# Transformer layer: gated convolution, local attention, feed-forward block and gated side input

A Trainium2 kernel in raw Bass, and a series of changes to it. Each change is traced through the code, then its result is given.

The kernel works through 2048 tokens in four chunks of 512, and each engine runs its own program inside one block, with a `Fori(0, CHUNKS)` loop on every engine but gpsimd, whose one loop runs over pairs of weight blocks. The sync engine streams 122 weight blocks per chunk into the two slots of `w_stage`; the scalar engine rounds each into `w_hi`, gpsimd subtracts to form `w_lo`, and the tensor engine sums three partial products in the eight PSUM banks. The vector engine does the norms, convolution taps, softmax statistics and residual additions, while the scalar engine does the activations and many of the PSUM reads. Many SBUF buffers lie over each other in one 22 KiB region and the PSUM banks change roles during a chunk. Semaphores alone order the engines, with waits that count a fixed number of increments per chunk.

## The inputs

The reference program's inputs, by name, type and shape:

~~~text
x: float32 [1, 2048, 1024]
p: float32 [1, 1, 2048, 256]
positions: int32 [1, 2048]
g_pre_mix: float32 [1, 1024]
w_in: float32 [1, 1024, 3840]
conv_dw_w: float32 [1, 31, 512]
conv_dw_b: float32 [1, 512]
conv_ln_g: float32 [1, 512]
conv_ln_b: float32 [1, 512]
w_conv_out: float32 [1, 512, 1024]
attn_sinks: float32 [1, 8]
w_attn_out: float32 [1, 512, 1024]
w_out: float32 [1, 1024, 1024]
g_post_mix: float32 [1, 1024]
g_pre_ffn: float32 [1, 1024]
w_up: float32 [1, 1024, 5632]
ffn_dw_w: float32 [1, 3, 2816]
ffn_dw_b: float32 [1, 2816]
w_down: float32 [1, 2816, 1024]
g_post_ffn: float32 [1, 1024]
w_ple: float32 [1, 256, 1024]
w_ple_gate: float32 [1, 1024, 1024]
~~~

## The kernel

This version passes the check below. Parts that the changes do not touch are left out, as marked.

~~~python
from contextlib import ExitStack
import numpy as np
import concourse.bass as bass
from concourse import mybir
F32 = mybir.dt.float32
F32R = mybir.dt.float32r
I32 = mybir.dt.int32
ALU = mybir.AluOpType
ACT = mybir.ActivationFunctionType
AX = mybir.AxisListType
ds = bass.ds
P = 128
D = 1024
SEQ = 2048
T = 512
CHUNKS = SEQ // T
TT = T // P
KD_ = D // P
CONV = 512
NC = CONV // P
TAPS = 31
HALO = TAPS - 1
EARLY = 15
LATE = TAPS - EARLY
TAPS_A, TAPS_B = 6, 10
HEADS = 8
HD = 64
PAIRS = HEADS // 2
CH = 64
SUB = T // CH
FF = 2816
NF = FF // P
F1 = 16
F2 = NF - F1
PLE = 256
NP = PLE // P
EPS = 1e-6
SCALE = HD ** -0.5
SLOTS = 2
B_GLU = 0
B_QKV = B_GLU + 2 * NC
B_GA = B_QKV + PAIRS + 2
B_MRG = B_GA + KD_
B_WO = B_MRG + 2 * KD_
# ... lines 45 to 48 left out
B_WP = B_DN2 + F2 * KD_ // 8
B_PG = B_WP + NP * KD_ // 8
NB = B_PG + KD_
assert NB == 122 and all(b % 2 == 0 for b in (B_QKV, B_GA, B_MRG, B_WO, B_UP1, B_DN1, B_UP2, B_DN2, B_WP, B_PG, NB))
COLS = {}
def _col(name, n):
    COLS[name] = sum(w for _, w in COLS.values()), n
# ... lines 56 to 59 left out
NCOL = sum(w for _, w in COLS.values())
N_X, N_LN, N_POST, N_PRE, N_PF = range(5)
NORMS = 5
Q_LN, Q_POST, Q_PRE, Q_PF = 0, NC, NC + KD_, NC + 2 * KD_
NQ = NC + 3 * KD_
TWO_PI = 2 * np.pi
# ... lines 66 to 68 left out
MAGIC = 1.5 * 2 ** 23
PI_IN = 3.1415925
def build_kernel(nc, x, p, positions, weights, columns, identity, out):
    with ExitStack() as ctx:
        top = [(nc.sbuf_base + 63) // 64 * 64]
        def region(nbytes):
            at = top[0]
            top[0] += (nbytes + 63) // 64 * 64
            assert top[0] <= nc.sbuf_usable_end, top[0]
            return at
        def sb(name, shape, dt, at=None):
            n = 4 * int(np.prod(shape[1:]))
            return nc.alloc_sbuf_tensor_at(name, shape, dt, offset=region(n) if at is None else at)
        K = 1024
# ... lines 83 to 109 left out
        at = region(22 * K)
        junk = sb("junk", [P, D], F32, at + 8 * K)
        u_tmp = sb("u_tmp", [P, 2, T], F32, at + 4 * K)
        qT = sb("qT", [P, PAIRS, T], F32, at)
        cos_t = sb("cos_t", [P, T], F32, at + 8 * K)
        sin_t = sb("sin_t", [P, T], F32, at + 10 * K)
        angle = sb("angle", [P, T], F32, at + 14 * K)
        turns = sb("turns", [P, T], F32, at + 16 * K)
        trig = sb("trig", [P, 2, T], F32, at + 18 * K)
        glu_sg = sb("glu_sg", [P, 2, T], F32, at + 12 * K)
        rope_a = sb("rope_a", [P, 2, T], F32, at + 12 * K)
        rope_b = sb("rope_b", [P, 2, T], F32, at + 16 * K)
        prob = sb("prob", [P, 2, PAIRS, P], F32, at + 8 * K)
# ... lines 123 to 132 left out
        g_conv = sb("g_conv", [P, 2, T], F32, at + 4 * K + 64)
        g_act = sb("g_act", [P, 2, T], F32, at + 8 * K + 64)
        f_val = sb("f_val", [P, 2, T], F32, at + 12 * K + 64)
        f_tmp = sb("f_tmp", [P, 2, T], F32, at + 16 * K + 64)
        ple_sg = sb("ple_sg", [P, 2, T], F32, at)
        ple_t = sb("ple_t", [P, 2, T], F32, at + 4 * K)
        pos_i = sb("pos_i", [P, T], I32)
        ssum = sb("ssum", [P, T], F32)
        sq = sb("sq", [P, 2, T], F32)
        diag = sb("diag", [P, TT, P], F32)
        r_ffn = sb("r_ffn", [P, T], F32)
        ident = sb("ident", [P, P], F32)
        ones = sb("ones", [P, P], F32)
# ... lines 146 to 159 left out
        ps = ctx.enter_context(nc.psum_tensor("ps", [P, 8, T], F32))
        SMALL, BC = 6, 7
        XT_BANK = 2
        QK_BANK = 2, 3, 0, 1, 4
        V_BANK = 5
        GA_BANK = 2
        SC = 0
        PV = 6
        GB_BANK, CV_BANK, AT_BANK = (0, 2), (1, 3), (4, 5)
        WO_BANK = 0, 2, 6, 7, 1, 3, 4, 5
        DN1_BANK = 4
        DN2_BANK = 4, 5, 0, 1
        PLE_BANK = 2, 3, 4, 5, 0, 1, 2, 3
        PG_BANK = 4, 5, 0, 1, 2, 3, 4, 5
        OT_BANK = 6, 7, 0, 1
        def column(name, i=0):
            first, n = COLS[name]
            return col[:, ds(first + i, 1)] if not isinstance(i, int) else col[:, first + i:first + i + 1]
        def column_range(name):
            first, n = COLS[name]
            return col[:, first:first + n]
        def four(ap):
            return ap.rearrange("p (t n) -> p t n", t=TT)
        def sem(name):
            return ctx.enter_context(nc.semaphore(name))
# ... lines 185 to 216 left out
        SETUPS = 7
        block = ctx.enter_context(nc.Block())
        @block.sync
        def _(sp):
            sp.dma_start(col[:, :], columns).then_inc(const_loaded, 16)
            sp.dma_start(ident[:, :], identity).then_inc(const_loaded, 16)
            def load_x(token):
                sp.dma_start(x_rows[:, :, :], x[ds(token, T), :].rearrange("(t p) d -> p t d", p=P)).then_inc(x_loaded, 16)
            def load_positions(token):
                sp.dma_start(pos_i[:, :], positions[0:1, ds(token, T)].broadcast_to([P, T])).then_inc(pos_loaded, 16)
            load_x(0)
            load_positions(0)
            with sp.Fori(0, CHUNKS) as c:
                def load_blocks(first, count):
                    with sp.Fori(0, count // 2) as i:
                        for par in range(2):
                            sp.wait_ge(w_lo_ready, c * NB + 2 * i + (first + par + 1))
                            sp.dma_start(w_stage[:, par].rearrange("p k n -> p (k n)"),
                                         weights[2 * i + (first + par)]).then_inc(w_loaded[par], 16)
                load_blocks(0, B_UP1)
                sp.wait_ge(c_lo, c * NC + NC)
                sp.dma_start(p_rows[:, :, :], p[ds(c * T, T), :].rearrange("(t p) d -> p t d", p=P)).then_inc(p_loaded, 16)
                load_positions(((c + 1) & (CHUNKS - 1)) * T)
                load_blocks(B_UP1, NB - B_UP1)
                load_x(((c + 1) & (CHUNKS - 1)) * T)
        @block.gpsimd
        def _(pool):
            pool.sem_inc(w_lo_ready, SLOTS)
            with pool.Fori(0, CHUNKS * NB // 2) as i:
                for par in range(2):
                    pool.wait_ge(w_hi_ready, 2 * i + (par + 1))
                    nc.gpsimd.tensor_tensor(w_lo[:, par], w_stage[:, par], w_hi[:, par].bitcast(F32),
                                            ALU.subtract).then_inc(w_lo_ready, 1)
        @block.scalar
        def _(act):
# ... lines 252 to 255 left out
            act.sem_inc(d1_out, 2)
            act.sem_inc(ple_sig, 2)
            act.sem_inc(os_out, 4)
            act.wait_ge(const_loaded, 32)
            act.wait_ge(setup, SETUPS)
            def x_square(c, t):
                if t == 0:
                    act.wait_ge(x_loaded, c * 16 + 16)
                copy(junk[:, :], x_rows[:, t], ACT.Square, accum_out=x_ss[:, t:t + 1]).then_inc(x_squared, 1)
                act.wait_ge(x_squared, c * TT + t + 1)
            def root(src, count):
                copy(n_root[:, :], src, ACT.Sqrt, bias=column("eps"), scale=1.0 / count).then_inc(root_ready, 1)
            for t in range(TT):
                x_square(0, t)
            root(x_ss[:, :], D)
            with act.Fori(0, CHUNKS) as c:
                def split(half, par):
                    act.wait_ge(block_done, c * NB + 2 * half + (par + 1))
                    act.wait_ge(w_loaded[par], (c * (NB // 2) + half + 1) * 16)
                    copy(w_hi[:, par], w_stage[:, par], ACT.Copy).then_inc(w_hi_ready, 1)
                def split_block(b):
                    split(b // 2, b % 2)
                def done(b):
                    act.wait_ge(block_done, c * NB + b + (1 + SLOTS))
                def square(q, src, slot):
                    act.wait_ge(ss_added, c * NQ + q + 1)
                    copy(sq[:, slot], src, ACT.Square).then_inc(sq_ready, 1)
                split(0, 0)
                split(0, 1)
                def u_tiles(i):
                    for n in range(2):
                        act.wait_ge(ut_ready, c * KD_ + 2 * i + (n + 1))
                        copy(u_hi[:, 2 * i + n], u_tmp[:, n], ACT.Copy).then_inc(u_hi_ready, 1)
                with act.Fori(0, 2) as i:
                    u_tiles(i)
                split(B_GLU // 2 + 1, 0)
                u_tiles(2)
                split(B_GLU // 2 + 1, 1)
                u_tiles(3)
                split_block(B_GLU + 4)
                act.wait_ge(trig_ready, c * 2 + 1)
                copy(sin_t[:, :], trig[:, 0], ACT.Sin, scale=column("sin_sign")).then_inc(trig_done, 1)
                act.wait_ge(trig_ready, c * 2 + 2)
                copy(cos_t[:, :], trig[:, 1], ACT.Sin).then_inc(trig_done, 1)
                act.wait_ge(out_stored, c * (16 * KD_) + 16 * KD_)
                split_block(B_GLU + 5)
                for j in range(NC):
                    if j >= 2:
                        split(B_GLU // 2 + j + 1, 0)
                    done(B_GLU + max(2 * j + 1, 3))
                    act.wait_ge(glu_done, c * NC + j + 1)
                    copy(glu_sg[:, j % 2], ps[:, 2 * j + 1], ACT.Sigmoid).then_inc(glu_sig, 1)
# ... lines 308 to 320 left out
                def attend_q(i):
                    for s in range(2):
                        now = ds(2 * CH * i + CH * s, CH)
                        copy(q_diag[0:CH, s, :, 0:CH], qT[0:CH, :, now], ACT.Copy)
                        copy(q_diag[CH:P, s, :, CH:P], qT[CH:P, :, now], ACT.Copy).then_inc(q_diag_ready, 1)
                act.wait_ge(rope_done, (c + 1) * (PAIRS + 1))
                act.wait_ge(q_zeroed, c + 1)
# ... lines 328 to 331 left out
                copy(v_even[CH:P, 0], v_even[CH:P, TT], ACT.Copy)
                copy(v_odd[:, :, :], v_new, ACT.Copy).then_inc(v_step, 1)
                act.wait_ge(v_step, c + 1)
                copy(v_even[0:CH, 0:TT], v_new[0:CH], ACT.Copy)
                copy(v_even[CH:P, 1:TT + 1], v_new[CH:P], ACT.Copy).then_inc(v_ready, 1)
                def attend_exp(i):
                    for s in range(2):
                        act.wait_ge(sm_ready, c * SUB + 2 * i + (s + 1))
                        for a in range(PAIRS):
                            copy(prob[:, s, a], ps[:, SC + s, P * a:P * a + P], ACT.Exp, bias=s_neg[:, s, a:a + 1],
                                 scale=SCALE, accum_out=s_den[:, s, a:a + 1])
                        copy(s_sinke[:, s], s_sink[:, s], ACT.Exp).then_inc(exp_done, 1)
# ... lines 344 to 371 left out
                def gate_b_tile(i, n):
                    act.wait_ge(merged, c * KD_ + 2 * i + (n + 1))
                    copy(gate_b[:, n], ps[:, GB_BANK[n]], ACT.Sigmoid).then_inc(gate_b_ready, 1)
                def centred_square(j):
                    act.wait_ge(ln_centred, c * NC + j + 1)
                    square(Q_LN + j, conv_acc[:, j], j % 2)
# ... lines 378 to 397 left out
                def merge_y(i):
                    for n in range(2):
                        act.wait_ge(yt_ready, c * KD_ + 2 * i + (n + 1))
                        copy(y_hi[:, 2 * i + n], y_tmp[:, n], ACT.Copy).then_inc(y_hi_ready, 1)
# ... lines 402 to 416 left out
                def out_projection(j):
                    done(B_WO + max(j, 3))
                    square(Q_POST + j, ps[:, WO_BANK[j]], j % 2)
                    copy(acc[:, j], ps[:, WO_BANK[j]], ACT.Copy).then_inc(y2_out, 1)
# ... lines 421 to 437 left out
                def mid_tiles(i):
                    for n in range(2):
                        act.wait_ge(ss_added, c * NQ + Q_PRE + 2 * i + (n + 1))
                        act.wait_ge(h_mid, c * KD_ + 2 * i + (n + 1))
                        copy(y_hi[:, 2 * i + n], h[:, 2 * i + n], ACT.Identity, bias=0.0,
                             scale=column("g_pre_ffn", 2 * i + n)).then_inc(u2_hi, 1)
                        copy(sq[:, n], h[:, 2 * i + n], ACT.Square).then_inc(sq_ready, 1)
# ... lines 445 to 453 left out
                act.wait_ge(bc_ready, c * NORMS + N_PRE + 1)
                copy(r_ffn[:, :], ps[:, BC], ACT.Copy).then_inc(r_ffn_ready, 1)
                split_block(B_UP1 + 5)
                def up(i, n, first_block, first_tile, splits=True):
# ... lines 458 to 467 left out
                    act.wait_ge(ft_ready, item)
                    copy(f_hi[:, 2 * i + (first_tile % F1 + n)], f_tmp[:, n], ACT.Copy).then_inc(f_hi_ready, 1)
                up(0, 0, B_UP1, 0, splits=False)
                split_block(B_UP1 + 6)
# ... lines 472 to 478 left out
                with act.Fori(0, KD_ // 2) as i:
                    for n in range(2):
                        split(B_DN1 // 2 + 2 * i + (n + 1), 0)
                        split(B_DN1 // 2 + 2 * i + (n + 1), 1)
                        copy(acc[:, 2 * i + n], ps[:, DN1_BANK + n], ACT.Copy).then_inc(d1_out, 1)
                for k in range(NP):
                    act.wait_ge(pt_done, c * NP + k + 1)
                    copy(f_hi[:, F1 - NP + k], ps[:, PV + k], ACT.Copy).then_inc(p_hi, 1)
                with act.Fori(0, F2 // 2) as i:
                    for n in range(2):
                        up(i, n, B_UP2, F1)
                nxt = B_DN2
                for j in range(KD_):
# ... lines 492 to 495 left out
                    square(Q_PF + j, acc[:, j], j % 2)
                act.wait_ge(ssum_done, c * (NORMS - 1) + 4)
                root(ps[:, SMALL, 0:TT], D)
                for j in range(6):
                    if j == 0:
                        split(B_WP // 2 + 1, 0)
                    done(B_WP + j // 4)
                    copy(ple[:, j], ps[:, PLE_BANK[j]], ACT.Copy).then_inc(ple_out, 1)
                def h3_tiles(i):
                    for n in range(2):
                        act.wait_ge(h3_mid, c * KD_ + 2 * i + (n + 1))
                        copy(y_hi[:, 2 * i + n], h[:, 2 * i + n], ACT.Copy).then_inc(h3_hi, 1)
                h3_tiles(0)
                split(B_PG // 2, 1)
                h3_tiles(1)
                split(B_PG // 2 + 1, 0)
                h3_tiles(2)
                split(B_PG // 2 + 1, 1)
                h3_tiles(3)
                for j in range(6, KD_):
                    copy(ple[:, j], ps[:, PLE_BANK[j]], ACT.Copy).then_inc(ple_out, 1)
                def ple_gate(j):
                    done(B_PG + max(j, 3))
                    act.wait_ge(out_ready, c * KD_ + j + 1)
                    copy(ple_sg[:, j % 2], ps[:, PG_BANK[j]], ACT.Sigmoid).then_inc(ple_sig, 1)
                def out_rows(f):
                    act.wait_ge(ot_done, c * KD_ + f + 1)
                    copy(ple[:, f], ps[:, OT_BANK[f % 4]], ACT.Copy).then_inc(os_out, 1)
                    act.wait_ge(os_out, c * KD_ + f + 5)
                    act.dma_start(out[ds(c * T, T), P * f:P * f + P].rearrange("(t p) d -> p t d", p=P),
                                  four(ple[:, f])).then_inc(out_stored, 16)
# ... lines 527 to 535 left out
                out_rows(0)
                ple_gate(5)
                out_rows(1)
                ple_gate(6)
                out_rows(2)
                out_rows(3)
                x_square(c + 1, 0)
                x_square(c + 1, 1)
                ple_gate(7)
                out_rows(4)
                out_rows(5)
                x_square(c + 1, 2)
                x_square(c + 1, 3)
                root(x_ss[:, :], D)
                out_rows(6)
                out_rows(7)
            act.wait_ge(out_stored, (CHUNKS + 1) * 16 * KD_)
        @block.tensor
        def _(pe):
            pe.sem_inc(block_done, SLOTS)
            pe.wait_ge(const_loaded, 32)
            pe.wait_ge(setup, SETUPS)
            with pe.Fori(0, CHUNKS) as c:
                def ready(b):
                    pe.wait_ge(w_lo_ready, c * NB + b + (1 + SLOTS))
                def product(bank, par, kk, hi, lo, start, stop):
                    nc.tensor.matmul(bank, w_hi[:, par, kk], hi, start=start, stop=False)
                    nc.tensor.matmul(bank, w_hi[:, par, kk], lo, start=False, stop=False)
                    return nc.tensor.matmul(bank, w_lo[:, par, kk], hi, start=False, stop=stop)
                def full_block(b, par, bank, hi, lo, between=None):
                    ready(b)
                    for k in range(8):
                        if k == 4 and between is not None:
                            between()
                        last = product(ps[:, bank], par, k, hi[:, k], lo[:, k], k == 0, k == 7)
                    last.then_inc(block_done, 1)
                def four_by_tile(b, banks, hi, lo, hi_there, lo_there):
                    for k in range(8):
                        if k % 2 == 0:
                            ready(b + k // 2)
                        pe.wait_ge(hi_there, c * KD_ + (k + 1))
                        par, first = k // 2 % 2, k % 2 * 4
                        for o in range(4):
                            nc.tensor.matmul(ps[:, banks[o]], w_hi[:, par, first + o], hi[:, k], start=(k == 0), stop=False)
                            nc.tensor.matmul(ps[:, banks[o]], w_lo[:, par, first + o], hi[:, k], start=False, stop=False)
                        pe.wait_ge(lo_there, c * KD_ + (k + 1))
                        for o in range(4):
                            last = nc.tensor.matmul(ps[:, banks[o]], w_hi[:, par, first + o], lo[:, k], start=False,
                                                    stop=(k == 7))
                        if k % 2 == 1:
                            last.then_inc(block_done, 1)
                def token_sums(n, q_end):
                    pe.wait_ge(ss_added, c * NQ + (q_end + 2))
                    for t in range(TT):
                        last = nc.tensor.matmul(ps[:, SMALL, t:t + 1], ssum[:, P * t:P * t + P], ones[:, 0:1],
                                                start=True, stop=True)
                    last.then_inc(ssum_done, 1)
                def spread(n):
                    pe.wait_ge(diag_ready, c * NORMS + (n + 1))
                    nc.tensor.matmul(ps[:, BC], ones[:, :], diag[:, :, :].rearrange("p t n -> p (t n)"),
                                     start=True, stop=True).then_inc(bc_ready, 1)
                pe.wait_ge(x_loaded, c * 16 + 16)
                pe.wait_ge(ple_sig, c * KD_ + 2)
                for f in range(KD_):
                    if f >= 4:
                        pe.wait_ge(h_loaded, c * KD_ + f - 3)
                    for t in range(TT):
                        last = nc.tensor.transpose(ps[:, XT_BANK + f % 4, P * t:P * t + P], x_rows[:, t, P * f:P * f + P], ident[:, :])
                    last.then_inc(xt_done, 1)
                pe.wait_ge(os_out, c * KD_ + 4)
                spread(N_X)
                pe.wait_ge(h_loaded, c * KD_ + KD_)
                four_by_tile(B_GLU, (0, 1, 2, 3), u_hi, u_lo, u_hi_ready, u_ready)
                for b in range(4, 8):
# ... lines 610 to 623 left out
                def scores(i):
                    for s in range(2):
                        pe.wait_ge(q_diag_ready, c * SUB + 2 * i + (s + 1))
                        for a in range(PAIRS):
                            lhs = q_diag[:, s, a]
# ... lines 629 to 638 left out
                def attend(i, more):
# ... lines 640 to 645 left out
                    for s in range(2):
                        pe.wait_ge(pn_ready, c * SUB + 2 * i + (s + 1))
                        pe.wait_ge(ao_lo, c * SUB + 2 * i + (s + 1))
                        for a in range(PAIRS):
                            last = nc.tensor.transpose(ps[:, PV + s, P * a:P * a + P], prob[:, s, a], ident[:, :])
# ... lines 651 to 653 left out
                    for s in range(2):
                        pe.wait_ge(pt_ready, c * SUB + 2 * i + (s + 1))
                        pe.wait_ge(v_cur_ready, c * SUB + 2 * i + (s + 1))
                        for a in range(PAIRS):
                            last = nc.tensor.matmul(ps[:, PV + s, P * a:P * a + P],
# ... lines 659 to 665 left out
                def attention_outs(i, b, par):
                    ready(b)
                    for n in range(2):
                        pe.wait_ge(merged, c * KD_ + 2 * i + (n + 1))
                        for k in range(NC):
                            last = product(ps[:, AT_BANK[n]], par, NC * n + k, ca_hi[:, NC + k], ca_lo[:, NC + k],
                                           k == 0, k == NC - 1)
                    last.then_inc(block_done, 1)
                def conv_outs(i, b, par):
                    ready(b)
                    pe.wait_ge(merged, c * KD_ + 2 * i + 2)
                    for k in range(NC):
                        pe.wait_ge(c_lo, c * NC + (k + 1))
                        for n in range(2):
                            last = product(ps[:, CV_BANK[n]], par, 2 * k + n, ca_hi[:, k], ca_lo[:, k], k == 0, k == NC - 1)
                    last.then_inc(block_done, 1)
                def conv_mean():
                    pe.wait_ge(ao_lo, c * SUB + (SUB + 2))
                    pe.wait_ge(ln_summed, c * (NC - 1) + NC - 1)
                    nc.tensor.matmul(ps[:, BC], ones[:, :], ssum[:, :], start=True, stop=True).then_inc(mean_ready, 1)
# ... lines 686 to 689 left out
                token_sums(N_LN, Q_LN + NC)
                pe.wait_ge(gate_b_ready, c * KD_ + 1)
                full_block(B_MRG + 3, 1, GB_BANK[0], u_hi, u_lo, between=lambda: spread(N_LN))
                conv_outs(0, B_MRG + 4, 0)
                pe.wait_ge(gate_b_ready, c * KD_ + 2)
                full_block(B_MRG + 5, 1, GB_BANK[1], u_hi, u_lo)
                attention_outs(1, B_MRG + 6, 0)
                conv_outs(1, B_MRG + 7, 1)
                with pe.Fori(2, KD_ // 2) as i:
                    for n in range(2):
                        pe.wait_ge(gate_b_ready, c * KD_ + 2 * i + (n - 1))
                        full_block(B_MRG + 4 * i + n, n, GB_BANK[n], u_hi, u_lo)
                    attention_outs(i, B_MRG + 4 * i + 2, 0)
                    conv_outs(i, B_MRG + 4 * i + 3, 1)
                pe.wait_ge(gate_b_ready, c * KD_ + KD_)
                four_by_tile(B_WO, WO_BANK[0:4], y_hi, y_lo, y_hi_ready, y_lo_ready)
                pe.wait_ge(merged, c * KD_ + (KD_ + 2))
                for j in range(4, KD_):
                    full_block(B_WO + j, j % 2, WO_BANK[j], y_hi, y_lo)
                pe.wait_ge(y2_out, c * KD_ + (4 + 4))
                token_sums(N_POST, Q_POST + KD_)
# ... lines 711 to 716 left out
                def up_pair(i, n, first_block, first_tile):
                    pe.wait_ge(val_read, c * NF + 2 * i + (first_tile + n + 1))
                    for half in range(2):
                        full_block(first_block + 4 * i + 2 * n + half, half, 2 * n + half, y_hi, y_lo)
# ... lines 721 to 802 left out
        def _(dve):
            V = nc.vector
# ... lines 805 to 814 left out
            dve.wait_ge(setup, SETUPS)
            def norm(c, n, src, count):
                at = (c * NORMS + n) * 6
                dve.wait_ge(root_ready, c * NORMS + (n + 1))
                V.tensor_scalar(n_var[:, :], src, 1.0 / count, EPS, ALU.mult, ALU.add).then_inc(norm_step, 1)
                V.reciprocal(n_r[:, :], n_root[:, :]).then_inc(norm_step, 1)
                dve.wait_ge(norm_step, at + 2)
                V.tensor_tensor(n_t[:, :], n_r[:, :], n_r[:, :], ALU.mult).then_inc(norm_step, 1)
                dve.wait_ge(norm_step, at + 3)
                V.tensor_tensor(n_t[:, :], n_t[:, :], n_var[:, :], ALU.mult).then_inc(norm_step, 1)
                dve.wait_ge(norm_step, at + 4)
                V.tensor_scalar(n_t[:, :], n_t[:, :], -0.5, 1.5, ALU.mult, ALU.add).then_inc(norm_step, 1)
                dve.wait_ge(norm_step, at + 5)
                V.tensor_tensor(n_r[:, :], n_r[:, :], n_t[:, :], ALU.mult).then_inc(norm_step, 1)
                dve.wait_ge(norm_step, at + 6)
                V.tensor_tensor(diag[:, :, :], ident[:, :].unsqueeze(1).broadcast_to([P, TT, P]),
                                n_r[:, :].unsqueeze(2).broadcast_to([P, TT, P]), ALU.mult).then_inc(diag_ready, 1)
            def angles(c):
                dve.wait_ge(pos_loaded, c * 16 + 16)
                step = [0]
                def trig_link(ins):
                    step[0] += 1
                    ins.then_inc(trig_step, 1)
                    dve.wait_ge(trig_step, c * 14 + step[0])
                trig_link(V.tensor_copy(angle[:, :], pos_i[:, :]))
                trig_link(V.tensor_scalar(angle[:, :], angle[:, :], column("inv_freq"), None, ALU.mult))
                for s in range(2):
                    r = trig[:, s]
                    trig_link(V.tensor_scalar(turns[:, :], angle[:, :], float(1 / TWO_PI), 0.25 * s, ALU.mult, ALU.add))
                    trig_link(V.tensor_scalar(turns[:, :], turns[:, :], MAGIC, -MAGIC, ALU.add, ALU.add))
                    trig_link(V.scalar_tensor_tensor(r, turns[:, :], -C1, angle[:, :], ALU.mult, ALU.add))
                    trig_link(V.scalar_tensor_tensor(r, turns[:, :], -C2, r, ALU.mult, ALU.add))
                    trig_link(V.scalar_tensor_tensor(r, turns[:, :], -C3, r, ALU.mult, ALU.add))
                    trig_link(V.tensor_scalar(r, r, s * np.pi / 2, PI_IN, ALU.add, ALU.min))
                    V.tensor_scalar(r, r, -PI_IN, None, ALU.max).then_inc(trig_ready, 1)
                assert step[0] == 14
            angles(0)
            with dve.Fori(0, CHUNKS) as c:
                def done(b):
                    dve.wait_ge(block_done, c * NB + b + (1 + SLOTS))
                def zero_sum(which):
                    V.memset(ssum[:, :], 0.0).then_inc(ss_zeroed, 1)
                def add_square(q, slot, which):
                    dve.wait_ge(ss_zeroed, c * 4 + (which + 1))
                    dve.wait_ge(sq_ready, c * NQ + q + 1)
                    dve.wait_ge(ss_added, c * NQ + q + 2)
                    V.tensor_tensor(ssum[:, :], ssum[:, :], sq[:, slot], ALU.add).then_inc(ss_added, 1)
                def load_h(first, end):
                    for j in range(first, end):
                        dve.wait_ge(xt_done, c * KD_ + j + 1)
                        V.tensor_scalar(h[:, j], ps[:, XT_BANK + j % 4], 1.0, None, ALU.mult).then_inc(h_loaded, 1)
                load_h(0, 4)
                norm(c, N_X, x_ss[:, :], D)
                load_h(4, KD_)
                dve.wait_ge(bc_ready, c * NORMS + N_X + 1)
                for j in range(KD_ + 1):
                    if j < KD_:
                        dve.wait_ge(h_loaded, c * KD_ + j + 1)
                        if j >= 2:
                            dve.wait_ge(u_ready, c * KD_ + j - 1)
                        V.scalar_tensor_tensor(u_tmp[:, j % 2], h[:, j], column("g_pre_mix", j), ps[:, BC],
                                               ALU.mult, ALU.mult).then_inc(ut_ready, 1)
                    if j >= 1:
                        dve.wait_ge(u_hi_ready, c * KD_ + j)
                        V.tensor_tensor(u_lo[:, j - 1], u_tmp[:, (j - 1) % 2], u_hi[:, j - 1].bitcast(F32),
                                        ALU.subtract).then_inc(u_ready, 1)
                def tap(j, t, count, beside):
                    src = conv_in[:, j, ds(t, T)]
                    dst = conv_acc[:, j]
                    if isinstance(t, int) and t == 0:
                        V.tensor_scalar(dst, src, column("conv_w", j * TAPS), column("conv_b", j),
                                        ALU.mult, ALU.add).then_inc(conv_tap, 1)
                    else:
                        dve.wait_ge(conv_tap, c * (NC * TAPS) + (count - beside + 1))
                        V.scalar_tensor_tensor(dst, src, column("conv_w", t + j * TAPS), dst, ALU.mult,
                                               ALU.add).then_inc(conv_tap, 1)
                def early_taps(pair, first, end):
                    for t in range(first, end):
                        for n in range(2):
                            tap(2 * pair + n, t, 2 * (pair * EARLY + t) + n, 2)
                def glu(pair):
                    for j in (2 * pair, 2 * pair + 1):
                        dve.wait_ge(glu_sig, c * NC + j + 1)
                        V.tensor_tensor(conv_in[:, j, HALO:], ps[:, 2 * j], glu_sg[:, j % 2], ALU.mult).then_inc(glu_done, 1)
                    dve.wait_ge(glu_done, c * NC + 2 * pair + 4)
# ... lines 900 to 904 left out
                glu(1)
                V.tensor_copy(conv_halo[:, :, :], conv_in[:, :, T:])
                dve.wait_ge(trig_done, c * 2 + 2)
                V.tensor_copy(k_dup[:, :, 0:CH], k_dup[:, :, T:T + CH]).then_inc(k_halo, 1)
                dve.wait_ge(k_halo, c + 1)
                for j in range(PAIRS + 1):
                    early_taps(1, min(EARLY, 4 * j), min(EARLY, 4 * j + 4))
                    if j == PAIRS:
                        V.memset(q_diag[:, :, :, :], 0.0).then_inc(q_zeroed, 1)
                    at = (c * (PAIRS + 1) + j) * 2
                    done(B_QKV + j)
                    dve.wait_ge(rope_swapped, c * (PAIRS + 1) + j + 1)
                    V.tensor_tensor(rope_a[:, j % 2], ps[:, QK_BANK[j]], cos_t[:, :], ALU.mult).then_inc(rope_step, 1)
# ... lines 918 to 923 left out
                            for to in range(2):
                                last = V.tensor_tensor(k_dup[CH * to:CH * to + CH, g, CH:], rope_a[CH * g:CH * g + CH, j % 2],
                                                       rope_b[CH * g:CH * g + CH, j % 2], ALU.add)
                        last.then_inc(rope_done, 1)
                    dve.wait_ge(rope_done, c * (PAIRS + 1) + j + 1)
                def score_maxima(i):
                    first = isinstance(i, int)
                    step = [0 if first else 1]
                    def link(ins):
                        step[0] += 1
                        ins.then_inc(sm_step, 1)
                        dve.wait_ge(sm_step, c * (SUB // 2 * 4 + 1) + i * 4 + step[0])
                    for s in range(2):
                        scores = four(ps[:, SC + s])
                        dve.wait_ge(qk_done, c * SUB + 2 * i + (s + 1))
                        if s == 0 and first:
                            link(V.tensor_tensor(scores[:, :, CH:], scores[:, :, CH:],
                                                 prev_bias[:, :].unsqueeze(1).broadcast_to([P, PAIRS, CH]), ALU.add))
                            V.memset(prev_bias[:, :], 0.0)
                        link(V.tensor_reduce(s_max[:, s], scores, AX.X, ALU.max))
                        link(V.scalar_tensor_tensor(s_m[:, s], s_max[:, s], SCALE, column_range("sinks"), ALU.mult, ALU.max))
                        V.tensor_tensor(s_sink[:, s], column_range("sinks"), s_m[:, s], ALU.subtract)
                        V.tensor_scalar(s_neg[:, s], s_m[:, s], -1.0, None, ALU.mult).then_inc(sm_ready, 1)
                def attend(i, more):
                    step = [0]
                    def link(ins):
                        step[0] += 1
                        ins.then_inc(pn_step, 1)
                        dve.wait_ge(pn_step, c * (SUB // 2 * 4) + i * 4 + step[0])
                    def taps(first, end):
                        for n in range(first, end):
                            tap(n % NC, i * (LATE // NC) + (EARLY + n // NC), i * LATE + (NC * EARLY + n), NC)
                    for s in range(2):
                        dve.wait_ge(exp_done, c * SUB + 2 * i + (s + 1))
                        link(V.tensor_tensor(s_den[:, s], s_den[:, s], s_sinke[:, s], ALU.add))
                        link(V.reciprocal(s_rec[:, s], s_den[:, s]))
# ... lines 960 to 965 left out
                    for s in range(2):
                        dve.wait_ge(ao_hi, c * SUB + 2 * i + (s + 1))
                        now = ds(2 * CH * i + CH * s, CH)
                        ao = four(ps[:, PV + s])
# ... lines 970 to 972 left out
                    if more:
                        taps(TAPS_B, LATE)
                        dve.wait_ge(conv_tap, c * (NC * TAPS) + NC * EARLY + i * LATE + LATE)
                score_maxima(0)
                with dve.Fori(0, SUB // 2 - 1) as i:
# ... lines 978 to 980 left out
                for j in range(1, NC):
                    V.tensor_tensor(ssum[:, :], conv_acc[:, 0] if j == 1 else ssum[:, :], conv_acc[:, j], ALU.add).then_inc(ln_summed, 1)
                    dve.wait_ge(ln_summed, c * (NC - 1) + j)
                dve.wait_ge(mean_ready, c + 1)
# ... lines 985 to 990 left out
                norm(c, N_LN, ps[:, SMALL, 0:TT], CONV)
                dve.wait_ge(bc_ready, c * NORMS + N_LN + 1)
                for j in range(NC + 2):
                    if j < NC:
# ... lines 995 to 1023 left out
                def normed(j, gain, step):
                    V.scalar_tensor_tensor(h_tmp[:, j % 2], acc[:, j], column(gain, j), ps[:, BC],
                                           ALU.mult, ALU.mult).then_inc(step, 1)
                def residual(j, step, there):
                    dve.wait_ge(step, c * KD_ + j + 1)
                    V.tensor_tensor(h[:, j], h[:, j], h_tmp[:, j % 2], ALU.add).then_inc(there, 1)
# ... lines 1030 to 1047 left out
                def up(i, first_block, first_tile, banks=(0, 2)):
# ... lines 1049 to 1051 left out
                    for n in range(2):
# ... lines 1053 to 1056 left out
                        def value():
                            done(first_block + (3 if together else 4 * i + 2 * n + 1))
                            V.tensor_tensor(f_val[:, n], ps[:, banks[n] + 1], r_ffn[:, :], ALU.mult).then_inc(val_read, 1)
# ... lines 1060 to 1062 left out
                        dve.wait_ge(ffn_step, at + 2)
                        V.tensor_scalar(halo, g_in[:, n, T:], 1.0, None, ALU.mult).then_inc(g_in_ready, 1)
                        if together:
                            value()
# ... lines 1067 to 1098 left out
                norm(c, N_PF, ps[:, SMALL, 0:TT], D)
                dve.wait_ge(bc_ready, c * NORMS + N_PF + 1)
                normed(0, "g_post_ffn", h3_step)
                for j in range(KD_ + 1):
# ... lines 1103 to 1109 left out
                    if j < KD_:
                        residual(j, h3_step, h3_mid)
                    if j >= 1:
                        dve.wait_ge(h3_hi, c * KD_ + j)
                        V.tensor_tensor(y_lo[:, j - 1], h[:, j - 1], y_hi[:, j - 1].bitcast(F32),
                                        ALU.subtract).then_inc(h3_lo, 1)
                angles(c + 1)
                with dve.Fori(0, KD_ // 2) as i:
                    dve.wait_ge(ple_out, c * KD_ + KD_)
                    for n in range(2):
                        item = c * KD_ + 2 * i + (n + 1)
                        dve.wait_ge(ple_sig, item + 2)
                        V.tensor_tensor(ple_t[:, n], ple[:, 2 * i + n], ple_sg[:, n], ALU.mult).then_inc(ple_mul, 1)
                        dve.wait_ge(ple_mul, item)
                        V.tensor_tensor(h[:, 2 * i + n], h[:, 2 * i + n], ple_t[:, n], ALU.add).then_inc(out_ready, 1)
                    dve.wait_ge(out_ready, c * KD_ + 2 * i + 4)
            dve.wait_ge(root_ready, CHUNKS * NORMS + 1)
def _tiles(w, rows, cols):
    return [w[r * P:(r + 1) * P, n * P:(n + 1) * P] for r, n in zip(rows, cols)]
def weight_stream(w_in, w_conv_out, w_attn_out, w_out, w_up, w_down, w_ple, w_ple_gate):
    tiles = []
    def column_of(w, n, rows=None):
        tiles.extend(_tiles(w, rows or range(w.shape[0] // P), [n] * (len(rows) if rows else w.shape[0] // P)))
    def four_by_tile(w, columns):
        for k in range(8):
            for n in columns:
                tiles.extend(_tiles(w, [k], [n]))
    def pairs(w, js, second):
        for j in js:
            column_of(w, j)
            column_of(w, second + j)
    four_by_tile(w_in, (0, NC, 1, NC + 1))
    pairs(w_in, range(2, NC), NC)
    first = 2 * NC
    for j in range(PAIRS + 2):
        column_of(w_in, first + j)
    first += PAIRS + 2
    for j in range(KD_):
        column_of(w_in, first + j)
    for j in range(0, KD_, 2):
        column_of(w_in, first + KD_ + j)
        column_of(w_in, first + KD_ + j + 1)
        column_of(w_attn_out, j)
        column_of(w_attn_out, j + 1)
        for k in range(NC):
            tiles.extend(_tiles(w_conv_out, [k, k], [j, j + 1]))
    first = 8 * (B_MRG + 3)
    conv_outs, gate_b = tiles[first:first + 8], tiles[first + 8:first + 16]
    tiles[first:first + 16] = gate_b + conv_outs
    four_by_tile(w_out, range(4))
    for j in range(4, KD_):
        column_of(w_out, j)
    four_by_tile(w_up, (0, NF, 1, NF + 1))
    pairs(w_up, range(2, F1), NF)
    for j in range(KD_):
        column_of(w_down, j, list(range(F1)))
    pairs(w_up, range(F1, NF), NF)
    for j in range(KD_):
        column_of(w_down, j, list(range(F1, NF)))
    for j in range(KD_):
        column_of(w_ple, j)
    four_by_tile(w_ple_gate, range(4))
    for j in range(4, KD_):
        column_of(w_ple_gate, j)
    stream = np.stack(tiles).reshape(NB, 8, P, P)
    return np.ascontiguousarray(stream.transpose(0, 2, 1, 3)).reshape(NB, P, 8 * P)
def column_array(g_pre_mix, conv_dw_w, conv_dw_b, conv_ln_g, conv_ln_b, g_post_mix, g_pre_ffn, ffn_dw_w, ffn_dw_b,
                 g_post_ffn, attn_sinks):
    def cols(v):
        return v.reshape(-1, P).T
    def taps(w):
        return w.T.reshape(-1, P, w.shape[0]).transpose(1, 0, 2).reshape(P, -1)
# ... lines 1182 to 1184 left out
    parts = {
# ... lines 1186 to 1189 left out
        "inv_freq": np.tile(inv_freq, P // half)[:, None], "sin_sign": sign[:, None],
# ... lines 1191 to 1193 left out
def kernel(x, p, positions, g_pre_mix, w_in, conv_dw_w, conv_dw_b, conv_ln_g, conv_ln_b, w_conv_out, attn_sinks,
# ... lines 1195 to 1210 left out
    args = {k: nc.dram_tensor(f"in_{k}", a.shape, mybir.dt.from_np(a.dtype), kind="ExternalInput").ap()
            for k, a in arrays.items()}
    out = nc.dram_tensor("out_h", (SEQ, D), F32, kind="ExternalOutput").ap()
# ... lines 1214 to 1217 left out
~~~

## The check

Each version is built for the chip and then run in the instruction-level simulator with its race detector on. The run must end, and the outputs must be finite and agree with the reference within bounds. A version can fail by a data race (a PSUM bank conflict among them), a semaphore race, a deadlock, NaN or inf, wrong values, a read of memory that it has not written, or a refusal by the build. The simulator fills memory that was never written with NaN and refuses most reads of bytes that still belong to an earlier tile.

## Change 1, to the kernel above

~~~diff
--- before.py
+++ after.py
@@ -221,7 +221,8 @@
             sp.dma_start(col[:, :], columns).then_inc(const_loaded, 16)
             sp.dma_start(ident[:, :], identity).then_inc(const_loaded, 16)
             def load_x(token):
-                sp.dma_start(x_rows[:, :, :], x[ds(token, T), :].rearrange("(t p) d -> p t d", p=P)).then_inc(x_loaded, 16)
+                for t in range(TT):
+                    sp.dma_start(x_rows[:, t], x[ds(token + P * t, P), :]).then_inc(x_loaded, 16)
             def load_positions(token):
                 sp.dma_start(pos_i[:, :], positions[0:1, ds(token, T)].broadcast_to([P, T])).then_inc(pos_loaded, 16)
             load_x(0)
@@ -259,8 +260,7 @@
             act.wait_ge(const_loaded, 32)
             act.wait_ge(setup, SETUPS)
             def x_square(c, t):
-                if t == 0:
-                    act.wait_ge(x_loaded, c * 16 + 16)
+                act.wait_ge(x_loaded, (c * TT + (t + 1)) * 16)
                 copy(junk[:, :], x_rows[:, t], ACT.Square, accum_out=x_ss[:, t:t + 1]).then_inc(x_squared, 1)
                 act.wait_ge(x_squared, c * TT + t + 1)
             def root(src, count):
@@ -594,7 +594,7 @@
                     pe.wait_ge(diag_ready, c * NORMS + (n + 1))
                     nc.tensor.matmul(ps[:, BC], ones[:, :], diag[:, :, :].rearrange("p t n -> p (t n)"),
                                      start=True, stop=True).then_inc(bc_ready, 1)
-                pe.wait_ge(x_loaded, c * 16 + 16)
+                pe.wait_ge(x_loaded, (c * TT + TT) * 16)
                 pe.wait_ge(ple_sig, c * KD_ + 2)
                 for f in range(KD_):
                     if f >= 4:
~~~

The change splits the load of x_rows into four DMAs, each adding 16 to x_loaded, and makes x_square wait per tile and the tensor engine for all four. Two things are to be checked: whether x_loaded at (c * TT + (t + 1)) * 16 implies that x_rows[:, t] has fully landed, and whether all four tiles have landed when the transposes pass (c * TT + TT) * 16.

`load_x` now issues four DMAs back to back, one for each `t`, with no wait between them. Each fills the 128 partitions of `x_rows[:, t]` and adds 16, so `load_x(0)` raises `x_loaded` from 0 to 64. The Trainium skill, "DMA: Bandwidth & Descriptors", states that a DMA of 128 partitions runs on 16 engines which finish independently, and that each posts its own count of one. Engines that finish early on tiles 1 to 3 therefore add to the same sum as those of tile 0.

`x_square(0, 0)` waits for `(0 * 4 + 1) * 16`, which is 16. Fifteen counts from tile 0 and one from tile 1 also make 16, while part of `x_rows[:, 0]` is still under way. The wait does not single out the first DMA, and the Square can read old bytes.

The tensor engine waits for 64, the full sum of all four. The next `load_x` stands behind `load_blocks`, whose blocks are used up only after this wait, so it adds nothing early. That place holds; the scalar wait for 16 does not.

Verdict: it fails with a semaphore race.

Result: the version failed with a semaphore race.

~~~text
SemaphoreRace: Activation (I-281) waits for semaphore $101 x_loaded >= 16, which can be met by SP (I-127) (incremented it to 16) and also by SP (I-130) (incremented it to 64): on hardware the wait may pass after either.
~~~

## Change 2, to the kernel above

This one passes the check and is taken as given; a later change starts from it.

~~~diff
--- before.py
+++ after.py
@@ -927,16 +927,15 @@
                         last.then_inc(rope_done, 1)
                     dve.wait_ge(rope_done, c * (PAIRS + 1) + j + 1)
                 def score_maxima(i):
-                    first = isinstance(i, int)
-                    step = [0 if first else 1]
+                    step = [0]
                     def link(ins):
                         step[0] += 1
                         ins.then_inc(sm_step, 1)
-                        dve.wait_ge(sm_step, c * (SUB // 2 * 4 + 1) + i * 4 + step[0])
+                        dve.wait_ge(sm_step, c * (SUB // 2 * 5) + i * 5 + step[0])
                     for s in range(2):
                         scores = four(ps[:, SC + s])
                         dve.wait_ge(qk_done, c * SUB + 2 * i + (s + 1))
-                        if s == 0 and first:
+                        if s == 0:
                             link(V.tensor_tensor(scores[:, :, CH:], scores[:, :, CH:],
                                                  prev_bias[:, :].unsqueeze(1).broadcast_to([P, PAIRS, CH]), ALU.add))
                             V.memset(prev_bias[:, :], 0.0)
~~~

## Change 3, on top of change 2

This one passes the check and is taken as given; a later change starts from it.

~~~diff
--- before.py
+++ after.py
@@ -113,6 +113,7 @@
         qT = sb("qT", [P, PAIRS, T], F32, at)
         cos_t = sb("cos_t", [P, T], F32, at + 8 * K)
         sin_t = sb("sin_t", [P, T], F32, at + 10 * K)
+        pos_i = sb("pos_i", [P, T], I32, at + 12 * K)
         angle = sb("angle", [P, T], F32, at + 14 * K)
         turns = sb("turns", [P, T], F32, at + 16 * K)
         trig = sb("trig", [P, 2, T], F32, at + 18 * K)
@@ -136,7 +137,6 @@
         f_tmp = sb("f_tmp", [P, 2, T], F32, at + 16 * K + 64)
         ple_sg = sb("ple_sg", [P, 2, T], F32, at)
         ple_t = sb("ple_t", [P, 2, T], F32, at + 4 * K)
-        pos_i = sb("pos_i", [P, T], I32)
         ssum = sb("ssum", [P, T], F32)
         sq = sb("sq", [P, 2, T], F32)
         diag = sb("diag", [P, TT, P], F32)
@@ -222,10 +222,8 @@
             sp.dma_start(ident[:, :], identity).then_inc(const_loaded, 16)
             def load_x(token):
                 sp.dma_start(x_rows[:, :, :], x[ds(token, T), :].rearrange("(t p) d -> p t d", p=P)).then_inc(x_loaded, 16)
-            def load_positions(token):
                 sp.dma_start(pos_i[:, :], positions[0:1, ds(token, T)].broadcast_to([P, T])).then_inc(pos_loaded, 16)
             load_x(0)
-            load_positions(0)
             with sp.Fori(0, CHUNKS) as c:
                 def load_blocks(first, count):
                     with sp.Fori(0, count // 2) as i:
@@ -236,7 +234,6 @@
                 load_blocks(0, B_UP1)
                 sp.wait_ge(c_lo, c * NC + NC)
                 sp.dma_start(p_rows[:, :, :], p[ds(c * T, T), :].rearrange("(t p) d -> p t d", p=P)).then_inc(p_loaded, 16)
-                load_positions(((c + 1) & (CHUNKS - 1)) * T)
                 load_blocks(B_UP1, NB - B_UP1)
                 load_x(((c + 1) & (CHUNKS - 1)) * T)
         @block.gpsimd
@@ -282,6 +279,10 @@
                     copy(sq[:, slot], src, ACT.Square).then_inc(sq_ready, 1)
                 split(0, 0)
                 split(0, 1)
+                with act.Fori(0, 2) as i:
+                    for n in range(4):
+                        act.wait_ge(xt_done, c * KD_ + 4 * i + (n + 1))
+                        copy(h[:, 4 * i + n], ps[:, XT_BANK + n], ACT.Copy).then_inc(h_loaded, 1)
                 def u_tiles(i):
                     for n in range(2):
                         act.wait_ge(ut_ready, c * KD_ + 2 * i + (n + 1))
@@ -292,13 +293,13 @@
                 u_tiles(2)
                 split(B_GLU // 2 + 1, 1)
                 u_tiles(3)
-                split_block(B_GLU + 4)
                 act.wait_ge(trig_ready, c * 2 + 1)
                 copy(sin_t[:, :], trig[:, 0], ACT.Sin, scale=column("sin_sign")).then_inc(trig_done, 1)
                 act.wait_ge(trig_ready, c * 2 + 2)
                 copy(cos_t[:, :], trig[:, 1], ACT.Sin).then_inc(trig_done, 1)
                 act.wait_ge(out_stored, c * (16 * KD_) + 16 * KD_)
-                split_block(B_GLU + 5)
+                split(B_GLU // 2 + 2, 0)
+                split(B_GLU // 2 + 2, 1)
                 for j in range(NC):
                     if j >= 2:
                         split(B_GLU // 2 + j + 1, 0)
@@ -701,7 +702,8 @@
                         full_block(B_MRG + 4 * i + n, n, GB_BANK[n], u_hi, u_lo)
                     attention_outs(i, B_MRG + 4 * i + 2, 0)
                     conv_outs(i, B_MRG + 4 * i + 3, 1)
-                pe.wait_ge(gate_b_ready, c * KD_ + KD_)
+                pe.wait_ge(merged, c * KD_ + (KD_ + 0))
+                pe.wait_ge(part_a_ready, c * KD_ + KD_)
                 four_by_tile(B_WO, WO_BANK[0:4], y_hi, y_lo, y_hi_ready, y_lo_ready)
                 pe.wait_ge(merged, c * KD_ + (KD_ + 2))
                 for j in range(4, KD_):
@@ -848,7 +850,7 @@
                     trig_link(V.tensor_scalar(r, r, s * np.pi / 2, PI_IN, ALU.add, ALU.min))
                     V.tensor_scalar(r, r, -PI_IN, None, ALU.max).then_inc(trig_ready, 1)
                 assert step[0] == 14
-            angles(0)
+            norm(0, N_X, x_ss[:, :], D)
             with dve.Fori(0, CHUNKS) as c:
                 def done(b):
                     dve.wait_ge(block_done, c * NB + b + (1 + SLOTS))
@@ -859,13 +861,6 @@
                     dve.wait_ge(sq_ready, c * NQ + q + 1)
                     dve.wait_ge(ss_added, c * NQ + q + 2)
                     V.tensor_tensor(ssum[:, :], ssum[:, :], sq[:, slot], ALU.add).then_inc(ss_added, 1)
-                def load_h(first, end):
-                    for j in range(first, end):
-                        dve.wait_ge(xt_done, c * KD_ + j + 1)
-                        V.tensor_scalar(h[:, j], ps[:, XT_BANK + j % 4], 1.0, None, ALU.mult).then_inc(h_loaded, 1)
-                load_h(0, 4)
-                norm(c, N_X, x_ss[:, :], D)
-                load_h(4, KD_)
                 dve.wait_ge(bc_ready, c * NORMS + N_X + 1)
                 for j in range(KD_ + 1):
                     if j < KD_:
@@ -878,6 +873,7 @@
                         dve.wait_ge(u_hi_ready, c * KD_ + j)
                         V.tensor_tensor(u_lo[:, j - 1], u_tmp[:, (j - 1) % 2], u_hi[:, j - 1].bitcast(F32),
                                         ALU.subtract).then_inc(u_ready, 1)
+                angles(c)
                 def tap(j, t, count, beside):
                     src = conv_in[:, j, ds(t, T)]
                     dst = conv_acc[:, j]
@@ -908,7 +904,7 @@
                 V.tensor_copy(k_dup[:, :, 0:CH], k_dup[:, :, T:T + CH]).then_inc(k_halo, 1)
                 dve.wait_ge(k_halo, c + 1)
                 for j in range(PAIRS + 1):
-                    early_taps(1, min(EARLY, 4 * j), min(EARLY, 4 * j + 4))
+                    early_taps(1, EARLY * j // (PAIRS + 1), EARLY * (j + 1) // (PAIRS + 1))
                     if j == PAIRS:
                         V.memset(q_diag[:, :, :, :], 0.0).then_inc(q_zeroed, 1)
                     at = (c * (PAIRS + 1) + j) * 2
@@ -1112,7 +1108,6 @@
                         dve.wait_ge(h3_hi, c * KD_ + j)
                         V.tensor_tensor(y_lo[:, j - 1], h[:, j - 1], y_hi[:, j - 1].bitcast(F32),
                                         ALU.subtract).then_inc(h3_lo, 1)
-                angles(c + 1)
                 with dve.Fori(0, KD_ // 2) as i:
                     dve.wait_ge(ple_out, c * KD_ + KD_)
                     for n in range(2):
@@ -1122,7 +1117,8 @@
                         dve.wait_ge(ple_mul, item)
                         V.tensor_tensor(h[:, 2 * i + n], h[:, 2 * i + n], ple_t[:, n], ALU.add).then_inc(out_ready, 1)
                     dve.wait_ge(out_ready, c * KD_ + 2 * i + 4)
-            dve.wait_ge(root_ready, CHUNKS * NORMS + 1)
+                norm(c + 1, N_X, x_ss[:, :], D)
+            dve.wait_ge(pos_loaded, (CHUNKS + 1) * 16)
 def _tiles(w, rows, cols):
     return [w[r * P:(r + 1) * P, n * P:(n + 1) * P] for r, n in zip(rows, cols)]
 def weight_stream(w_in, w_conv_out, w_attn_out, w_out, w_up, w_down, w_ple, w_ple_gate):
~~~

## Change 4, to the kernel above

~~~diff
--- before.py
+++ after.py
@@ -282,6 +282,10 @@
                     copy(sq[:, slot], src, ACT.Square).then_inc(sq_ready, 1)
                 split(0, 0)
                 split(0, 1)
+                with act.Fori(0, 2) as i:
+                    for n in range(4):
+                        act.wait_ge(xt_done, c * KD_ + 4 * i + (n + 1))
+                        copy(h[:, 4 * i + n], ps[:, XT_BANK + n], ACT.Copy).then_inc(h_loaded, 1)
                 def u_tiles(i):
                     for n in range(2):
                         act.wait_ge(ut_ready, c * KD_ + 2 * i + (n + 1))
@@ -292,13 +296,13 @@
                 u_tiles(2)
                 split(B_GLU // 2 + 1, 1)
                 u_tiles(3)
-                split_block(B_GLU + 4)
                 act.wait_ge(trig_ready, c * 2 + 1)
                 copy(sin_t[:, :], trig[:, 0], ACT.Sin, scale=column("sin_sign")).then_inc(trig_done, 1)
                 act.wait_ge(trig_ready, c * 2 + 2)
                 copy(cos_t[:, :], trig[:, 1], ACT.Sin).then_inc(trig_done, 1)
                 act.wait_ge(out_stored, c * (16 * KD_) + 16 * KD_)
-                split_block(B_GLU + 5)
+                split(B_GLU // 2 + 2, 0)
+                split(B_GLU // 2 + 2, 1)
                 for j in range(NC):
                     if j >= 2:
                         split(B_GLU // 2 + j + 1, 0)
~~~

The change adds scalar-engine copies of the transposed x from PSUM into h, each incrementing h_loaded, beside the existing load_h, and moves one weight split later. Two things are to be checked: whether h_loaded rises by exactly the KD_ per chunk that its waits assume, and whether each h tile and each XT_BANK bank is accessed by the scalar and vector engines in an enforced order.

`load_h` still gives `h_loaded` eight increments per chunk on the vector engine, and the added scalar loop gives eight more: 16 against the `c * KD_` in the waits. In the first chunk the tensor engine transposes f = 0 to 3 into banks 2 to 5. At f = 4 it waits for `h_loaded` at `c * KD_ + f - 3`, which is 1, and either engine's copy of tile 0 supplies it.

At f = 4 the bank `XT_BANK + f % 4` is 2 again. The vector engine has `angles(0)` queued ahead of `load_h(0, 4)`, and its read of bank 2 waits only for `xt_done` at 1, met by the f = 0 transposes. Once the scalar copy has counted, nothing orders that vector read against the f = 4 write. The Trainium skill, "PSUM — Partial Sum Buffer", states that two engines on one bank and quadrant collide and that the read returns wrong data.

The two copies of each tile also write `h[:, j]` unordered, and the surplus count loosens later chunks. Bank 2 is already lost at the first vector read of chunk 0.

Verdict: it fails with a data race.

Result: the version failed with a data race.

~~~text
PsumBankConflict: PSUM bank conflict (core 0): DVE READ(ps) and the earlier PE WRITE(ps) both use PSUM bank 2, partitions 0-31, and nothing orders them: the earlier instruction is PE instruction #20 and engine DVE is only synchronized with PE instructions through #4. Two engines may not access one 2048-byte PSUM bank within the same 32-partition quadrant at the same time, reads included and whether or not their bytes overlap (here partitions 0-127 on PE and 0-127 on DVE): the bank is one single-ported RAM per partition and the hardware does not arbitrate. On trn2 the NEFF runs to completion and NRT reports TRAINIUM_NC_ERROR_TYPE_PSUM_COLLISION (NRT_EXEC_COMPLETED_WITH_ERR, code 1004), a colliding read can return corrupted data and a colliding Activation or DVE write is mostly dropped; measured for every pairing of a PE write, an Activation read or write and a DVE read or write in one block, clean across quadrants and across banks. Order the two with a semaphore wait, or put them on different banks. (neuron-cc's scheduler fences such pairs, in a pass concourse does not run; Tile serializes the accesses to each PSUM bank.)
[cut]
~~~

## Change 5, on top of change 3

~~~diff
--- before.py
+++ after.py
@@ -702,8 +702,7 @@
                         full_block(B_MRG + 4 * i + n, n, GB_BANK[n], u_hi, u_lo)
                     attention_outs(i, B_MRG + 4 * i + 2, 0)
                     conv_outs(i, B_MRG + 4 * i + 3, 1)
-                pe.wait_ge(merged, c * KD_ + (KD_ + 0))
-                pe.wait_ge(part_a_ready, c * KD_ + KD_)
+                pe.wait_ge(gate_b_ready, c * KD_ + KD_)
                 four_by_tile(B_WO, WO_BANK[0:4], y_hi, y_lo, y_hi_ready, y_lo_ready)
                 pe.wait_ge(merged, c * KD_ + (KD_ + 2))
                 for j in range(4, KD_):
~~~

The change replaces the waits on merged and part_a_ready before the B_WO four_by_tile with one wait on gate_b_ready. Two things are to be checked: whether gate_b_ready at c * KD_ + KD_ implies that the last scalar reads of both GB_BANK banks are complete, and whether the last readers of banks 6 and 7 are ordered before four_by_tile writes them without the removed waits.

`gate_b_tile` ends in `copy(gate_b[:, n], ps[:, GB_BANK[n]], ACT.Sigmoid).then_inc(gate_b_ready, 1)`, one increment per tile and eight per chunk. The tensor loop asks for c * 8 + 5 and c * 8 + 6 before it refills banks 0 and 2 for tiles 6 and 7, so their reads are increments 7 and 8. The increment is attached to the copy itself, and `c * KD_ + KD_` covers both.

`four_by_tile` writes `WO_BANK[0:4]`, banks 0, 2, 6 and 7. Bank 6 last held the sums of `token_sums(N_LN, Q_LN + NC)`. The `root_ready` wait and the `norm_step` waits put both reads of them ahead of `diag_ready`, for which `spread(N_LN)` has waited. Bank 7 holds that spread, which scales the conv tiles, and `conv_outs` has waited for `c_lo` of all four.

The removed `merged` wait asked for c * 8 + 8, which `conv_outs` with i = 3 already asks. Attention and conv products lie in banks 4, 5, 1 and 3, which are rewritten only after `merged` at `KD_ + 2`, so losing `part_a_ready` exposes none of them.

Verdict: it passes the check.

Result: the version passed the check.
